# A change to a kernel

A Trainium2 kernel in Tile. Each change is traced through the code before it is run; then its result is given, and at the end why.

## The reference

~~~python
import numpy as np
def setup_inputs():
    batch, seq, dim = 16, 1024, 512
    return {
        "x": np.random.randn(batch, seq, dim).astype(np.float32),
        "gamma": np.ones(dim, dtype=np.float32),
    }
def reference(x: np.ndarray, gamma: np.ndarray) -> np.ndarray:
    eps = 1e-5
    rms = np.sqrt(np.mean(x ** 2, axis=-1, keepdims=True) + eps)
    return (x / rms * gamma).astype(np.float32)
import numpy as _np_drawn
_drawn = setup_inputs
def setup_inputs():
    _np_drawn.random.seed(118808517)
    return _drawn()
~~~

## The kernel

This version passes the check below.

~~~python
from contextlib import ExitStack
import concourse.bass as bass
import concourse.tile as tile
from concourse import bass_utils, mybir
from concourse._compat import with_exitstack
@with_exitstack
def kernel_body(
    ctx: ExitStack,
    tc: tile.TileContext,
    x: bass.AP,
    gamma: bass.AP,
    out: bass.AP,
):
    nc = tc.nc
    P = nc.NUM_PARTITIONS
    eps = 1e-5
    fp32 = mybir.dt.float32
    AF = mybir.ActivationFunctionType
    OP = mybir.AluOpType
    xf = x.flatten_outer_dims()
    of = out.flatten_outer_dims()
    N, D = xf.shape
    R = 16
    G = 8
    assert N == 8 * P * R
    xv = xf.rearrange("(t p r) d -> t p r d", p=P, r=R)
    ov = of.rearrange("(t p r) d -> t p r d", p=P, r=R)
    const = ctx.enter_context(tc.tile_pool(name="const", bufs=1))
    stats = ctx.enter_context(tc.tile_pool(name="stats", bufs=4))
    psum = ctx.enter_context(tc.tile_pool(name="psum", bufs=1, space=bass.MemoryType.PSUM))
    slots = [const.tile([P, R, D], fp32, name=f"slot{i}") for i in range(6)]
    def load(t, slot, r0, r1):
        nc.sync.dma_start(out=slots[slot][:, r0:r1], in_=xv[t][:, r0:r1])
    def store(t, slot, r0, r1):
        nc.sync.dma_start(out=ov[t][:, r0:r1], in_=slots[slot][:, r0:r1])
    for t in range(6):
        load(t, t, 0, R)
    gamma_row = const.tile([1, D], fp32)
    nc.scalar.dma_start(out=gamma_row, in_=gamma.unsqueeze(0))
    ones_col = const.tile([1, P], fp32)
    nc.vector.memset(ones_col, 1.0)
    gamma_psum = psum.tile([P, D], fp32)
    nc.tensor.matmul(gamma_psum, ones_col, gamma_row, start=True, stop=True)
    gamma_b = const.tile([P, D], fp32)
    nc.vector.tensor_copy(out=gamma_b, in_=gamma_psum)
    eps_t = const.tile([P, 1], fp32)
    nc.vector.memset(eps_t, eps)
    sq_scratch = const.tile([P, D], fp32)
    def compute(slot, r0, r1):
        for g in range(r0, r1, G):
            ss = stats.tile([P, G], fp32, name="ss")
            rms = stats.tile([P, G], fp32, name="rms")
            rstd = stats.tile([P, G], fp32, name="rstd")
            for r in range(G):
                nc.scalar.activation(
                    out=sq_scratch,
                    in_=slots[slot][:, g + r, :],
                    func=AF.Square,
                    accum_out=ss[:, r : r + 1],
                )
            nc.scalar.activation(out=rms, in_=ss, func=AF.Sqrt, bias=eps_t, scale=1.0 / D)
            nc.vector.reciprocal(out=rstd, in_=rms)
            for r in range(G):
                nc.vector.scalar_tensor_tensor(
                    out=slots[slot][:, g + r, :],
                    in0=slots[slot][:, g + r, :],
                    scalar=rstd[:, r : r + 1],
                    in1=gamma_b,
                    op0=OP.mult,
                    op1=OP.mult,
                )
    for t in range(8):
        slot = t % 6
        compute(slot, 0, R)
        store(t, slot, 0, R)
        if t == 1:
            load(6, 0, 0, R)
        if t == 2:
            load(7, 1, 0, R)
_INS = ['x', 'gamma']
_OUTS = [((16, 1024, 512), 'float32')]
def kernel(**inputs):
    import numpy as _np
    import concourse.bacc as _bacc
    import concourse.tile as _tile
    from concourse import mybir as _mybir
    from concourse.bass_utils import run_bass_kernel_spmd as _run
    nc = _bacc.Bacc("TRN2", target_bir_lowering=False, num_devices=1)
    arrays, args = {}, []
    for name in _INS:
        a = _np.ascontiguousarray(inputs[name])
        if a.dtype.kind in "iu":
            a = a.astype(_np.int64)
        arrays[f"in_{name}_dram"] = a
        args.append(nc.dram_tensor(f"in_{name}_dram", a.shape, _mybir.dt.from_np(a.dtype), kind="ExternalInput").ap())
    for i, (shape, dtype) in enumerate(_OUTS):
        dt = _mybir.dt.from_np(_np.dtype(dtype))
        args.append(nc.dram_tensor(f"out_{i}_dram", shape, dt, kind="ExternalOutput").ap())
    with _tile.TileContext(nc) as tc:
        kernel_body(tc, *args)
    r = _run(nc, [arrays], core_ids=[0])
    got = tuple(r.results[0][f"out_{i}_dram"] for i in range(len(_OUTS)))
    return got[0]
~~~

## The check

Each version is built for the chip and then run in the instruction-level simulator with its race detector on. The run must end, and the outputs must be finite and agree with the reference within bounds. A version can fail by a data race, a semaphore race, a deadlock, NaN or inf, wrong values, a read of memory that it has not written, or a refusal by the build. The simulator fills memory that was never written with NaN and refuses most reads of bytes that still belong to an earlier tile. Tile gives a tile its slot at its first write; tiles of one tag take their slots in the order in which the code first writes them, while other ready work may be reordered; a deadlock over slots is found when the kernel is built.

## Change 1, to the kernel above

~~~diff
--- before.py
+++ after.py
@@ -20,63 +20,126 @@
     xf = x.flatten_outer_dims()
     of = out.flatten_outer_dims()
     N, D = xf.shape
-    R = 16
-    G = 8
-    assert N == 8 * P * R
+    R = 32
+    G = 16
+    H = 3
+    A = 2 * H
+    S = 3
+    assert N == 4 * P * R
     xv = xf.rearrange("(t p r) d -> t p r d", p=P, r=R)
     ov = of.rearrange("(t p r) d -> t p r d", p=P, r=R)
     const = ctx.enter_context(tc.tile_pool(name="const", bufs=1))
-    stats = ctx.enter_context(tc.tile_pool(name="stats", bufs=4))
     psum = ctx.enter_context(tc.tile_pool(name="psum", bufs=1, space=bass.MemoryType.PSUM))
-    slots = [const.tile([P, R, D], fp32, name=f"slot{i}") for i in range(6)]
-    def load(t, slot, r0, r1):
-        nc.sync.dma_start(out=slots[slot][:, r0:r1], in_=xv[t][:, r0:r1])
-    def store(t, slot, r0, r1):
-        nc.sync.dma_start(out=ov[t][:, r0:r1], in_=slots[slot][:, r0:r1])
-    for t in range(6):
-        load(t, t, 0, R)
-    gamma_row = const.tile([1, D], fp32)
-    nc.scalar.dma_start(out=gamma_row, in_=gamma.unsqueeze(0))
-    ones_col = const.tile([1, P], fp32)
-    nc.vector.memset(ones_col, 1.0)
-    gamma_psum = psum.tile([P, D], fp32)
-    nc.tensor.matmul(gamma_psum, ones_col, gamma_row, start=True, stop=True)
-    gamma_b = const.tile([P, D], fp32)
-    nc.vector.tensor_copy(out=gamma_b, in_=gamma_psum)
-    eps_t = const.tile([P, 1], fp32)
-    nc.vector.memset(eps_t, eps)
-    sq_scratch = const.tile([P, D], fp32)
-    def compute(slot, r0, r1):
-        for g in range(r0, r1, G):
-            ss = stats.tile([P, G], fp32, name="ss")
-            rms = stats.tile([P, G], fp32, name="rms")
-            rstd = stats.tile([P, G], fp32, name="rstd")
-            for r in range(G):
+    rows = const.tile([P, S * R, D], fp32, name="rows")
+    gamma_row = const.tile([1, D], fp32, name="gamma_row")
+    ones_col = const.tile([1, P], fp32, name="ones_col")
+    gamma_b = const.tile([P, D], fp32, name="gamma_b")
+    eps_t = const.tile([P, 1], fp32, name="eps_t")
+    scratch = const.tile([P, G - A, D], mybir.dt.bfloat16, name="scratch")
+    ss = const.tile([P, G], fp32, name="ss")
+    rms = const.tile([P, G], fp32, name="rms")
+    rstd = const.tile([P, G], fp32, name="rstd")
+    gamma_psum = psum.tile([P, D], fp32, name="gamma_psum")
+    sq = [psum.tile([P, H, D], fp32, name=f"sq{i}") for i in range(2)]
+    with tc.tile_critical():
+        sem = {}
+        def semaphore(name):
+            sem[name] = nc.alloc_semaphore(name)
+            return sem[name]
+        landed, squared, summed, rooted, done = map(
+            semaphore, ("landed", "squared", "summed", "rooted", "done")
+        )
+        gamma_in, ones_set, gamma_mm, eps_set, recip, summing = map(
+            semaphore, ("gamma_in", "ones_set", "gamma_mm", "eps_set", "recip", "summing")
+        )
+        n_dma = [0]
+        def load(t, r0, r1):
+            s = semaphore(f"ld{t}_{r0}")
+            b = (t % S) * R
+            nc.sync.dma_start(out=rows[:, b + r0 : b + r1], in_=xv[t][:, r0:r1]).then_inc(s, 16)
+            return s
+        def store(t, r0, r1):
+            s = semaphore(f"st{t}_{r0}")
+            b = (t % S) * R
+            nc.sync.dma_start(out=ov[t][:, r0:r1], in_=rows[:, b + r0 : b + r1]).then_inc(s, 16)
+            return s
+        loads = [load(0, 0, 16), load(0, 16, 32)]
+        nc.sync.wait_ge(done, 1)
+        stores = [store(0, 0, 1)]
+        loads.append(load(1, 0, 32))
+        loads.append(load(2, 0, 16))
+        stores.append(store(0, 1, 2))
+        loads.append(load(2, 16, 32))
+        nc.sync.wait_ge(done, 2)
+        stores.append(store(0, 2, 32))
+        nc.sync.wait_ge(done, 3)
+        stores.append(store(1, 0, 16))
+        for s in stores[:3]:
+            nc.sync.wait_ge(s, 16)
+        loads.append(load(3, 0, 16))
+        loads.append(load(3, 16, 32))
+        nc.sync.wait_ge(done, 4)
+        stores.append(store(1, 16, 32))
+        nc.sync.wait_ge(done, 6)
+        stores.append(store(2, 0, 32))
+        nc.sync.wait_ge(done, 7)
+        stores.append(store(3, 0, 16))
+        nc.sync.wait_ge(done, 8)
+        stores.append(store(3, 16, 32))
+        for s in stores[3:]:
+            nc.sync.wait_ge(s, 16)
+        nc.scalar.dma_start(out=gamma_row, in_=gamma.unsqueeze(0)).then_inc(gamma_in, 16)
+        nc.vector.memset(ones_col, 1.0).then_inc(ones_set, 1)
+        nc.vector.memset(eps_t, eps).then_inc(eps_set, 1)
+        nc.tensor.wait_ge(gamma_in, 16)
+        nc.tensor.wait_ge(ones_set, 1)
+        nc.tensor.matmul(gamma_psum, ones_col, gamma_row, start=True, stop=True).then_inc(gamma_mm, 1)
+        for s, n in zip(loads, (1, 1, 2, 1, 1, 1, 1)):
+            nc.tensor.wait_ge(s, 16)
+            nc.tensor.sem_inc(landed, n)
+        nc.scalar.wait_ge(eps_set, 1)
+        nc.scalar.sem_inc(summing, 1)
+        with nc.scalar.Fori(0, 4 * R // G, 1) as i:
+            b = (i % (S * R // G)) * G
+            nc.scalar.wait_ge(landed, 1).then_inc(landed, -1)
+            for h in range(2):
                 nc.scalar.activation(
-                    out=sq_scratch,
-                    in_=slots[slot][:, g + r, :],
+                    out=sq[h], in_=rows[:, bass.DynSlice(b + h * H, H)], func=AF.Square
+                ).then_inc(squared, 1)
+            nc.scalar.wait_ge(summing, 1).then_inc(summing, -1)
+            for r in range(A, G):
+                acc = nc.scalar.activation(
+                    out=scratch[:, r - A],
+                    in_=rows[:, bass.DynSlice(b + r, 1)],
                     func=AF.Square,
                     accum_out=ss[:, r : r + 1],
                 )
-            nc.scalar.activation(out=rms, in_=ss, func=AF.Sqrt, bias=eps_t, scale=1.0 / D)
-            nc.vector.reciprocal(out=rstd, in_=rms)
+            acc.then_inc(summing, 1)
+            nc.scalar.wait_ge(summed, 1).then_inc(summed, -1)
+            nc.scalar.activation(out=rms, in_=ss, func=AF.Sqrt, bias=eps_t, scale=1.0 / D).then_inc(rooted, 1)
+        nc.vector.wait_ge(gamma_mm, 1)
+        nc.vector.tensor_copy(out=gamma_b, in_=gamma_psum)
+        with nc.vector.Fori(0, 4 * R // G, 1) as i:
+            b = (i % (S * R // G)) * G
+            for h in range(2):
+                nc.vector.wait_ge(squared, 1).then_inc(squared, -1)
+                red = nc.vector.tensor_reduce(
+                    out=ss[:, h * H : h * H + H], in_=sq[h], axis=mybir.AxisListType.X, op=OP.add
+                )
+            red.then_inc(summed, 1)
+            nc.vector.wait_ge(rooted, 1).then_inc(rooted, -1)
+            nc.vector.reciprocal(out=rstd, in_=rms).then_inc(recip, 1)
+            nc.vector.wait_ge(recip, 1).then_inc(recip, -1)
             for r in range(G):
-                nc.vector.scalar_tensor_tensor(
-                    out=slots[slot][:, g + r, :],
-                    in0=slots[slot][:, g + r, :],
+                y = nc.vector.scalar_tensor_tensor(
+                    out=rows[:, bass.DynSlice(b + r, 1)],
+                    in0=rows[:, bass.DynSlice(b + r, 1)],
                     scalar=rstd[:, r : r + 1],
                     in1=gamma_b,
                     op0=OP.mult,
                     op1=OP.mult,
                 )
-    for t in range(8):
-        slot = t % 6
-        compute(slot, 0, R)
-        store(t, slot, 0, R)
-        if t == 1:
-            load(6, 0, 0, R)
-        if t == 2:
-            load(7, 1, 0, R)
+            y.then_inc(done, 1)
 _INS = ['x', 'gamma']
 _OUTS = [((16, 1024, 512), 'float32')]
 def kernel(**inputs):
~~~

### Trace

1. Hunks in order.
 - Constants: `R = 32`, `G = 16`, `H = 3`, `A = 6`, `S = 3`. The row space becomes 4 tiles of 128 x 32 rows.
 - Pools: `stats` goes, `rows` replaces the six slots, and `scratch` becomes bf16 `[P, 10, D]`. `ss`, `rms` and `rstd` become single buffers, and PSUM gains `sq0` and `sq1`.
 - A `tile_critical` block adds hand-written semaphores and the SP load and store queue. The PE queue turns load completions into `landed`.
 - ACT and DVE become 8-trip `Fori` loops indexed with `DynSlice`. Tile's own semaphores no longer cover this code.

2. Space.
 - `rows` is 96 x 2048 = 196608 bytes. `gamma_row` 2048, `ones_col` 512, `gamma_b` 2048, `scratch` 10 x 512 x 2 = 10240, three statistics tiles 192, `eps_t` at most 32.
 - The total is 211680, against about 208 KiB, so SBUF fits by about 1,200 bytes.
 - PSUM holds 1 + 3 + 3 = 7 banks of 8. The fp32 matmul output of 512 columns is exactly one bank.

3. Do the indices cover every row?
 - `b = (i % 6) * 16`. Trip 0 gives 0, trip 1 gives 16, trip 4 gives 64 (t=2), trip 5 gives 80, trip 6 gives 0 and trip 7 gives 16.
 - Loads use `(t % S) * R`, which is 0, 32, 64, 0. The two agree.
 - Within a group, rows 0 to 2 and 3 to 5 go to PSUM, and rows 6 to 15 use `accum_out`. The reduce fills `ss` columns 0 to 5 and ACT fills columns 6 to 15, so no column stays unwritten.

4. Does SP reach every load?
 - Loads 0a and 0b go first. `done` 1 needs only 0a. Loads 1, 2a and 2b follow, then the waits for `done` 2 and 3, which need 0b and load 1.
 - Tile 3 reuses rows 0 to 31 after waits on `stores[:3]`, which are st0_0, st0_1 and st0_2. They cover rows 0:1, 1:2 and 2:32, so the reuse is guarded by full DMA completions.
 - Stores for tiles 1, 2 and 3 wait for `done` 3, 4, 6, 7 and 8. All rows are stored and no wait depends on a later instruction.

5. Tokens on `landed`.
 - `(1, 1, 2, 1, 1, 1, 1)` sums to 8 against 8 trips. Load 1 gives the two tokens for trips 2 and 3.
 - Each load has its own semaphore, as the Trainium skill on DMA asks for transfers in flight, and PE passes tokens on in order. Trip 6 needs the seventh token, which is load 3a. These counts match.

6. `squared` and the PSUM buffers.
 - ACT adds one after each half and DVE takes one before each reduce. ACT starts the next trip's `sq` writes only after `wait_ge(summed, 1)`, and `summed` is on the h=1 reduce, so both reads are behind it.
 - While DVE reads `sq0`, ACT may write `sq1`, which lies in other banks. There is no bank conflict.

7. DVE chain.
 - `rms` is read only after `rooted`. `rstd` is written by the reciprocal, which increments `recip`, and DVE waits on `recip` before using `rstd` as a scalar. That is the same-engine read-after-write guard.
 - `gamma_b` is copied earlier on the same queue, so the reciprocal's completion stands behind it. In-place row writes start after `rooted`, which follows all ACT reads of the group.
 - `rms` is rewritten in trip i+1 only after `summed` of that trip, which DVE issues after the wait on `recip` of trip i.

8. ACT chain: what orders the accumulator columns before the Sqrt?
 - The last square has `acc.then_inc(summing, 1)`. The next lines are `wait_ge(summed, 1)` and the Sqrt with `in_=ss`, all 16 columns.
 - `summed` comes from the DVE reduce, which depends only on `squared`, incremented before the accumulating squares. It says nothing about columns 6 to 15.

9. Where is `summing` waited on?
 - It is waited on before the r loop: `nc.scalar.wait_ge(summing, 1).then_inc(summing, -1)`, and it is seeded by `nc.scalar.sem_inc(summing, 1)`.
 - Trip 0: the seed gives 1, the wait takes it to 0, the ten squares issue and the last one will raise it to 1. The Sqrt of trip 0 does not look at it. Trip 1 consumes that 1 before its own squares.
 - So the wait protects `scratch` and `ss` from the next trip's writes and is one stage too late for the Sqrt. Trip 7 leaves 1 unused.

10. Can another wait stand in?
 - By the measured rates, the two reduces of 1536 elements take about 3.3 µs and run beside ten squares of 512 elements, about 6 µs. `summed` may be met while squares are still running.
 - The wait is handled by the sequencer and does not drain ACT. The Trainium skill on VectorE says a same-engine read-after-write needs a semaphore, and names a ScalarE accumulator output read stale by the next op. Column 15 is written by the instruction directly in front of the Sqrt.
 - Nothing orders write and read on any trip.

11. Remaining places.
 - The activation output `[P, D]` against input `[P, 1, D]` has equal element counts; the builder's view of it is not printed. The PSUM writes are fp32 and the bf16 `scratch` is in SBUF, both legal.
 - `eps_t` is guarded by `eps_set`, and the matmul by `gamma_in` and `ones_set`.

12. Weighing. Space, coverage, queue progress and PSUM hand-offs hold. The fault is the accumulator columns of `ss` read by the Sqrt with no completed-write wait between, present in all eight trips and so met in trip 0. A race detector should report it before values matter. The smaller risk is a shape refusal at build. The forecast is a data race on `ss`.

Verdict before the run: it fails with a data race (chance of passing: 10 in 100).

### Result

The version failed with a data race.

~~~text
RaceCondition: Single-core race (core 0)
READ(ss_67) without proper synchronization with prior op WRITE(ss_67) which is Activation instruction #4, but this READ is only synchronized with Activation instructions through #3.
Prior Instruction I-136 : ACT Activation out=[dt.bfloat16@scratch_66_set:[[5120, 128], [1, 512]], dt.float32@ss_67_set+6:[[16, 128], [1, 1]]] in=[dt.float32@rows_61_set:R[Activation_tmp_244][[49152, 128], [1, 512]], 0, 1, 0] func=ActivationFunctionType.Square 
Current Instruction I-147 : ACT Activation out=[dt.float32@rms_68_set:[[16, 128], [1, 16]]] in=[dt.float32@ss_67_set:[[16, 128], [1, 16]], dt.float32@eps_t_65_set:[[1, 128], [1, 1]], 0.001953125, 0] func=ActivationFunctionType.Sqrt  update:S[rooted]++1
~~~

## Trying a fix

Step 8 found this fault, with step 9 placing the misplaced wait. I-136 writes `ss+6`, so it is the `r = 6` square, ACT #4; I-147 is the Sqrt, ordered only through #3. The repair must make the Sqrt wait for the tenth square's own `summing` increment, without the seed.

~~~diff
--- before.py
+++ after.py
@@ -99,5 +99,4 @@
             nc.tensor.sem_inc(landed, n)
         nc.scalar.wait_ge(eps_set, 1)
-        nc.scalar.sem_inc(summing, 1)
         with nc.scalar.Fori(0, 4 * R // G, 1) as i:
             b = (i % (S * R // G)) * G
@@ -107,5 +106,4 @@
                     out=sq[h], in_=rows[:, bass.DynSlice(b + h * H, H)], func=AF.Square
                 ).then_inc(squared, 1)
-            nc.scalar.wait_ge(summing, 1).then_inc(summing, -1)
             for r in range(A, G):
                 acc = nc.scalar.activation(
@@ -116,4 +114,5 @@
                 )
             acc.then_inc(summing, 1)
+            nc.scalar.wait_ge(summing, 1).then_inc(summing, -1)
             nc.scalar.wait_ge(summed, 1).then_inc(summed, -1)
             nc.scalar.activation(out=rms, in_=ss, func=AF.Sqrt, bias=eps_t, scale=1.0 / D).then_inc(rooted, 1)
~~~

Each trip now raises `summing` once and takes it once before the Sqrt, so eight increments meet eight waits and the count ends at 0. The wait also precedes the next trip's writes to `scratch` and `ss`. Tile space and the other semaphore counts stay as they were. The remaining risk is a later hazard the first message hid, such as `ss` or `rstd` being overwritten on the same engine after a read. Chance of passing: 86 in 100.

The patched version failed with a data race.

~~~text
RaceCondition: Single-core race (core 0)
WRITE(ss_67) without proper synchronization with prior op READ(ss_67) which is Activation instruction #14, but this WRITE is only synchronized with Activation instructions through #13.
Prior Instruction I-146 : ACT Activation out=[dt.float32@rms_68_set:[[16, 128], [1, 16]]] in=[dt.float32@ss_67_set:[[16, 128], [1, 16]], dt.float32@eps_t_65_set:[[1, 128], [1, 1]], 0.001953125, 0] func=ActivationFunctionType.Sqrt  update:S[rooted]++1
Current Instruction I-134 : ACT Activation out=[dt.bfloat16@scratch_66_set:[[5120, 128], [1, 512]], dt.float32@ss_67_set+6:[[16, 128], [1, 1]]] in=[dt.float32@rows_61_set:R[Activation_tmp_243][[49152, 128], [1, 512]], 0, 1, 0] func=ActivationFunctionType.Square 
~~~

### A second try, on top of the first

The first fault is gone and a hidden one shows: the Sqrt now runs, and the detector flags a write after its read. Per trip ACT issues two halves, ten squares (#4 to #13 in trip 0) and the Sqrt, I-146, #14. I-134 writes `ss+6`, so it is trip 1's `r = 6` square, ordered only through #13, the `summing` wait. `rooted` goes to DVE, and trip 1's squares precede ACT's next `summed` wait. Dropping the seeded wait did not cause this: it too counted only squares. ACT must see the Sqrt complete first. DVE has the same slip: sixteen `scalar_tensor_tensor` reads of `rstd` precede the next reciprocal's write, and only SP waits on `done`. Both are mended by an own-engine wait, after which the sequencer raises `rooted` or `done`.

~~~diff
--- before.py
+++ after.py
@@ -116,5 +116,7 @@
             nc.scalar.wait_ge(summing, 1).then_inc(summing, -1)
             nc.scalar.wait_ge(summed, 1).then_inc(summed, -1)
-            nc.scalar.activation(out=rms, in_=ss, func=AF.Sqrt, bias=eps_t, scale=1.0 / D).then_inc(rooted, 1)
+            nc.scalar.activation(out=rms, in_=ss, func=AF.Sqrt, bias=eps_t, scale=1.0 / D).then_inc(summing, 1)
+            nc.scalar.wait_ge(summing, 1).then_inc(summing, -1)
+            nc.scalar.sem_inc(rooted, 1)
         nc.vector.wait_ge(gamma_mm, 1)
         nc.vector.tensor_copy(out=gamma_b, in_=gamma_psum)
@@ -139,5 +141,7 @@
                     op1=OP.mult,
                 )
-            y.then_inc(done, 1)
+            y.then_inc(recip, 1)
+            nc.vector.wait_ge(recip, 1).then_inc(recip, -1)
+            nc.vector.sem_inc(done, 1)
 _INS = ['x', 'gamma']
 _OUTS = [((16, 1024, 512), 'float32')]
~~~

`summing` and `recip` each get two increments and two takes per trip, strictly alternating, and end at 0. `rooted` still gets one increment per trip and `done` still reaches 8. The Sqrt completes before the next squares, and all `rstd` reads complete before the next reciprocal. Waiting and then using `sem_inc` is the form PE already uses for `landed`. The main risk is a further hazard or semaphore race in a later trip; space is unchanged. Chance of passing: 84 in 100.

The patched version passed the check.

The pass bears out both ACT waits: the second run got past the first race, and this one past the race with the Sqrt's read. The second try is wrong that DVE has the same slip. In trip i+1 the h=1 reduce stands behind trip i's row multiplies on the DVE queue and raises `summed` when it completes. The Sqrt waits for `summed`, and the next reciprocal waits for `rooted`, which follows the Sqrt, so the reads of `rstd` were already ordered before the next write. The added DVE wait on `recip` after the row multiplies is therefore more order than `rstd` needs, and no run tested it alone. The patch cures the races, keeps the change, and gives up overlap: ACT waits for the Sqrt before the next trip's PSUM squares, and DVE for the row multiplies before the next reduces. It was not run on a chip.

## Why change 1 failed

The deciding rule for the first fault is the one step 10 takes from the Trainium skill on VectorE: a same-engine read-after-write needs a semaphore. That page measured on trn2 a ScalarE accumulator output read stale as the next op's `scale` operand. A chip may be harmed here too, but with `ss` as the main input this was neither measured there nor run.

The second fault has its own rule, shown by the second run: the race detector also wants the Sqrt's read of `ss` finished before a later ACT instruction overwrites it, and program order on ACT does not satisfy it. No stale result on a chip is claimed for that write-after-read.

In the first kernel Tile generated both orders, and `stats` rotated four buffers for `ss`. Inside `tile_critical`, with a single `ss`, both were left to hand.

The trace in hindsight. The forecast was right, by the right cause. Step 8 decided it and step 9 showed why `summing` does not help. Step 9 is false where "the wait protects `scratch` and `ss` from the next trip's writes": the token it consumes is raised by the last square, before the previous Sqrt, so it does not order that Sqrt's read of `ss` against the new writes to columns 6 to 15. The second run reported exactly this. Step 12 therefore named one fault where two stood. Step 10 stresses column 15, while the first message names column 6; both lacked the wait. Step 7 checks `rms` across trips but not `rstd`, which the chain over `summed` and `rooted` also orders; no run reported `rstd`. The total of 211680 bytes and the token sum of 8 recount correctly. The shape doubt in step 11 is settled, since the patched version keeps those operands.

To carry over. When a change moves a write and its reader on the same engine into a hand-synchronized critical block, as here the squares with `accum_out` and the Sqrt, check that a wait which the last write's completion stands behind, or an explicit drain, lies between it and the reader in the same trip. The write's own semaphore is the plain form. A seeded token consumed one trip later, or a signal from DVE work that does not depend on those writes, gives no such order. Where the buffer is single, check also that the reader's completion is ordered before the next trip's write, for instance by a wait on its own semaphore or by a chain through another engine, as `summed` and `rooted` give for `rstd`.
